# A change to a kernel

A Trainium2 kernel in Tile for eight cores. Each change is traced through the code before it is run; then its result is given, and at the end why.

## The inputs

From the reference program:

~~~python
D_MODEL = 1024
BATCH = 1
SEQ = 256
DEPTH = 2
D_POOL = D_MODEL // 2
POOL_WINDOWS = (2, 4, 8, 16)
N_POOL_GROUPS = len(POOL_WINDOWS)
POOL_GROUP = D_POOL // N_POOL_GROUPS
D_ATTN = D_MODEL // 2
HEAD_DIM = 64
N_HEADS = D_ATTN // HEAD_DIM
DILATED_PATTERNS = ((128, 1), (512, 4), (2048, 16))
Q_BLOCK = 128
D_IN = D_POOL + 3 * D_ATTN
D_FF = 2816
N_EXPERTS = 8
TOP_K = 2
D_FF_EXPERT = 3584
EPS = 1e-6
N_DENSE = (DEPTH + 1) // 2
N_MOE = DEPTH // 2
kernel_name = "hybrid_pool_dilated_attn_moe_block"
_drawn_inputs = setup_float32
def setup_float32(seed: int = 0) -> dict:
    key = jax.random.key(0)
    ks = jax.random.split(key, 20)
    f32 = jnp.float32
    nrm = lambda k, shape, fan_in: jax.random.normal(k, shape, f32) * (fan_in ** -0.5)
    gain = lambda k, shape: 1.0 + 0.05 * jax.random.normal(k, shape, f32)
    return {
        "x": jax.random.normal(ks[0], (BATCH, SEQ, D_MODEL), f32),
        "norm_mix": gain(ks[1], (DEPTH, D_MODEL)),
        "w_in": nrm(ks[2], (DEPTH, D_MODEL, D_IN), D_MODEL),
        "w_pool": nrm(ks[3], (DEPTH, N_POOL_GROUPS, POOL_GROUP, POOL_GROUP), POOL_GROUP),
        "pool_scale": gain(ks[4], (DEPTH, D_POOL)),
        "attn_gain": gain(ks[5], (DEPTH, D_ATTN)),
        "w_out": nrm(ks[6], (DEPTH, D_MODEL, D_MODEL), D_MODEL),
        "norm_ffn": gain(ks[7], (DEPTH, D_MODEL)),
        "ffn_wg": nrm(ks[8], (N_DENSE, D_MODEL, D_FF), D_MODEL),
        "ffn_wu": nrm(ks[9], (N_DENSE, D_MODEL, D_FF), D_MODEL),
        "ffn_wd": nrm(ks[10], (N_DENSE, D_FF, D_MODEL), D_FF),
        "w_router": nrm(ks[11], (N_MOE, D_MODEL, N_EXPERTS), D_MODEL),
        "moe_wg": nrm(ks[12], (N_MOE, N_EXPERTS, D_MODEL, D_FF_EXPERT), D_MODEL),
        "moe_wu": nrm(ks[13], (N_MOE, N_EXPERTS, D_MODEL, D_FF_EXPERT), D_MODEL),
        "moe_wd": nrm(ks[14], (N_MOE, N_EXPERTS, D_FF_EXPERT, D_MODEL), D_FF_EXPERT),
        "final_norm": gain(ks[15], (D_MODEL,)),
    }
def setup_float32(seed=0):
    import zlib
    import numpy as np
    out = dict(_drawn_inputs(seed))
    spreads = {}
    factors = {}
    for name, (base, spread) in spreads.items():
        noise = np.random.default_rng([zlib.crc32(name.encode()), seed]).standard_normal(out[name].shape)
        drawn = base * np.exp(spread * noise) if base else spread * noise
        out[name] = __import__('jax').numpy.asarray(drawn.astype(out[name].dtype))
    for name, factor in factors.items():
        out[name] = (out[name] * factor).astype(out[name].dtype)
    return out
def setup_inputs():
    return {k: jnp.asarray(v).astype(jnp.bfloat16) for k, v in setup_float32(0).items()}
~~~

## The kernel

This version passes the check below. Lines that stand in the diff are not repeated here, as marked.

~~~python
import contextlib
import numpy as np
from concourse import mybir
import concourse.bass as bass
F32 = mybir.dt.float32
I32 = mybir.dt.int32
BF = mybir.dt.bfloat16
ACT = mybir.ActivationFunctionType
ALU = mybir.AluOpType
AX = mybir.AxisListType
# ... lines 11 to 16 stand in the diff
        "norm_ffn": (None, ALL),
        "ffn_wg": (None, None, ALL),
        "ffn_wu": (None, None, ALL),
        "ffn_wd": (None, ALL, None),
        "w_router": (None, ALL, None),
        "moe_wg": (None, ALL, None, None),
        "moe_wu": (None, ALL, None, None),
        "moe_wd": (None, ALL, None, None),
        "final_norm": (ALL,),
    }
def _mask_const():
    q = np.arange(256)[:, None]
    k = np.arange(256)[None, :]
    d = q - k
    c = np.zeros((256, 256))
    for window, dil in ((128, 1), (512, 4), (2048, 16)):
        c += (d >= 0) & (d % dil == 0) & (d // dil <= window // dil)
    m = np.where(c > 0, np.log(np.maximum(c, 1)), -1e30).astype(np.float32)
    return np.ascontiguousarray(m.reshape(2, 128, 256).transpose(1, 0, 2))
def _band_const():
    t = np.arange(256)
    out = np.zeros((8, 256, 256))
    for core in range(8):
        w = (2, 4, 8, 16)[core // 2]
        lo = np.maximum(t + 1 - w, 0)
        cnt = t + 1 - lo
        src = np.arange(256)[:, None]
        out[core] = ((src >= lo[None]) & (src <= t[None])) / cnt[None]
        out[core] -= np.eye(256)
    return np.ascontiguousarray(out.reshape(8, 2, 128, 256).transpose(0, 2, 1, 3)).astype(mybir.dt.np(BF))
def kernel(tc, ins, outs):
    nc = tc.nc
    out = outs[0]
    V, S, T, P = nc.vector, nc.scalar, nc.tensor, nc.gpsimd
    pid = nc.partition_id()
    npb = mybir.dt.np(BF)
    ident_d = nc.inline_tensor(np.eye(128).astype(npb), name="ident_c")
    mask_d = nc.inline_tensor(_mask_const(), name="mask_c")
    band_d = nc.inline_tensor(_band_const(), name="band_c")
    tri_d = nc.inline_tensor(np.triu(np.ones((128, 128)), 1).astype(npb), name="tri_c")
    iota_d = nc.inline_tensor((np.arange(256) - 1000).astype(np.float32), name="iota_c")
# ... lines 58 to 69 stand in the diff
                kw["tag"] = tag
            if bufs:
                kw["bufs"] = bufs
            return (p or main).tile(shape, dt, name=name, **kw)
# ... lines 74 to 113 stand in the diff
        for h in range(4):
            ld(out=fgu[:, 2 * h:2 * h + 2, 0], in_=ins["ffn_wg"][0, 256 * h:256 * h + 256].rearrange("(k p) f -> p k f", p=128))
            ld(out=fgu[:, 2 * h:2 * h + 2, 1], in_=ins["ffn_wu"][0, 256 * h:256 * h + 256].rearrange("(k p) f -> p k f", p=128))
        for h in range(2):
            ld(out=fwd[:, h], in_=ins["ffn_wd"][0, 128 * h:128 * h + 128])
        ld(out=fwd[0:96, 2], in_=ins["ffn_wd"][0, 256:352])
        load_win(1)
        load_mix(1)
        wr = sb([128, 8], BF, "wr")
        ld(out=wr[:], in_=ins["w_router"][0])
        gR = sb([128, 128], BF, "gR")
        ld(out=gR[:], in_=ins["norm_ffn"][1].partition_broadcast(128))
        fnR = sb([128, 128], BF, "fnR")
        ld(out=fnR[:], in_=ins["final_norm"][:].partition_broadcast(128))
        tri = sb([128, 128], BF, "tri")
        ld(out=tri[:], in_=tri_d[:])
        iota = sb([128, 256], F32, "iota")
        ld(out=iota[:], in_=iota_d[:].partition_broadcast(128))
        NG, FG = 7, 512
        wgs, wus = [], []
        for g in range(NG):
            pair = []
            for nm in ("moe_wg", "moe_wu"):
# ... lines 137 to 153 stand in the diff
        onesb = sb([128, 128], BF, "onesb")
# ... lines 155 to 161 stand in the diff
            ssas[nm] = sb([128, 9, c], F32, f"ssa{nm}")
            P.memset(ssas[nm][:, 8:9], EPS)
        def rstd(ssa, c, nm):
            t = sb([128, c], F32, f"rt{nm}", tag="rt", bufs=2)
            V.tensor_reduce(t[:], ssa[:].rearrange("p r c -> p c r"), AX.X, ALU.add)
            rc = sb([128, c], F32, f"rc{nm}", tag="rc", bufs=3)
            P.tensor_tensor(rc[:], t[:], mhalf[:, 0:c], ALU.pow)
# ... lines 169 to 189 stand in the diff
                i2 = cc.remote_dma_broadcast_einops(hT[:], msg[:], remote_sem=cc.sems[1], repeat="R p f -> S p R f")
                cc.wait_inc(cc.sems[0], i1, acquire=[ssa[:, 0:8]])
                cc.wait_inc(cc.sems[1], i2, acquire=[hT[:]])
            return hT, rstd(ssa, 2, nm)
# ... lines 194 to 218 stand in the diff
                T.matmul(p_[:], qT[:, i], kT[:, 0:128 * (i + 1)], start=True, stop=True)
                psc.append(p_)
            pd = ps([128, 256], F32, "pd")
# ... lines 222 to 257 stand in the diff
            T.matmul(po[:, 128:256], vo[:, 0], pT[:, 1], start=True, stop=False)
            T.matmul(po[:, 128:256], vo[:, 1], pT[:, 2], start=False, stop=True)
            V.tensor_scalar(yT[64:128], po[64:128], gyf[64:128, l:l + 1], None, ALU.mult)
            S.activation(sq[64:128], po[64:128], ACT.Square)
# ... lines 262 to 270 stand in the diff
                i2 = cc.remote_dma_broadcast_einops(ssa[:, 0:8], ss[:], remote_sem=cc.sems[1], repeat="R p f -> S p R f")
# ... lines 272 to 278 stand in the diff
                sl = slice(64 * h, 64 * h + 64)
                for j in range(2):
                    for k in range(8):
                        T.matmul(p_[:, j], yA[sl, k, 128 * j:128 * j + 128], wout[l][sl, k], start=(k == 0), stop=(k == 7))
# ... lines 283 to 289 stand in the diff
            rec = sb([128, 8, 2, 128], BF, f"rs{nm}", tag="rs")
            with tc.collective(replica_groups=GROUPS, shared_outs=[rec[:]], sems=1) as cc:
                i1 = cc.remote_dma_broadcast_einops(
# ... lines 293 to 303 stand in the diff
            rh = sb([128, 2], F32, "rh", ep)
            V.tensor_scalar(rh[:], rc[:], 0.5, None, ALU.mult)
            rq = sb([128, 2], F32, "rq", ep)
            V.tensor_tensor(rq[:], rc[:], rh[:], ALU.mult)
            h = sb([128, 2, 352], BF, "hf", ep)
            hfT = sb([128, 3, 2, 128], BF, "hfT", ep)
            ysend = sb([128, 8, 2, 128], BF, "ysf", tag="ysend")
            pgu = []
            for j in range(2):
                pg = ps([128, 352], F32, "pg")
                pu = ps([128, 352], F32, "pu")
                for q, p_ in ((0, pg), (1, pu)):
                    for k in range(8):
                        T.matmul(p_[:], hT[:, k, 128 * j:128 * j + 128], fgu[:, k, q], start=(k == 0), stop=(k == 7))
# ... lines 318 to 324 stand in the diff
                pt = ps([128, 3, 128], BF, "pt")
                for f in range(3):
                    m = (128, 128, 96)[f]
                    T.transpose(pt[0:m, f], h[:, j, 128 * f:128 * f + m], ident[:])
                S.copy(hfT[:, 0:2, j], pt[:, 0:2])
                V.tensor_copy(hfT[0:96, 2, j], pt[0:96, 2])
                for q in range(2):
                    py = ps([128, 512], F32, "py")
                    for f in range(3):
                        m = (128, 128, 96)[f]
                        T.matmul(py[:], hfT[0:m, f, j], fwd[0:m, f, 512 * q:512 * q + 512], start=(f == 0), stop=(f == 2))
                    dst = ysend[:, 4 * q:4 * q + 4, j]
                    src = py[:].rearrange("p (s d) -> p s d", s=4)
                    if q:
                        V.tensor_copy(dst, src)
# ... lines 340 to 371 stand in the diff
            T.matmul(plp[:, j], mT[:, j], wr[:], start=True, stop=True)
        V.tensor_copy(pl[:, :, 0:8], plp[:])
        X = sb([128, 8, 2, 128], BF, "X", tag="rs")
        pla = sb([128, 8, 18], F32, "pla")
        with tc.collective(replica_groups=GROUPS, shared_outs=[X[:], pla[:]], sems=2) as cc:
            i1 = cc.remote_dma_broadcast_einops(X[:].rearrange("p r j d -> p r (j d)"), msg[:].rearrange("p j d -> p (j d)"), remote_sem=cc.sems[0], repeat="R p f -> S p R f")
            i2 = cc.remote_dma_broadcast_einops(pla[:], pl[:].rearrange("p j c -> p (j c)"), remote_sem=cc.sems[1], repeat="R p f -> S p R f")
            cc.wait_inc(cc.sems[0], i1, acquire=[X[:]])
            cc.wait_inc(cc.sems[1], i2, acquire=[pla[:]])
        lg = sb([128, 2, 9], F32, "lg")
        V.tensor_reduce(lg[:].rearrange("p j c -> p (j c)"), pla[:].rearrange("p r c -> p c r"), AX.X, ALU.add)
        me = sb([128, 2], F32, "me")
        V.tensor_scalar(me[:], lg[:, :, 8], EPS, None, ALU.add)
        rc = sb([128, 2], F32, "rce")
        P.tensor_tensor(rc[:], me[:], mhalf[:, 0:2], ALU.pow)
        top = sb([128, 2, 8], F32, "top")
        mk = sb([128, 2, 8], F32, "mk")
# ... lines 389 to 395 stand in the diff
        for j in range(2):
            T.matmul(pcn[:], onesb[:], mo[:, j:j + 1], start=(j == 0), stop=(j == 1))
        prk = ps([128, 2], F32, "prk")
        T.matmul(prk[:, 0:1], tri[:], mo[:, 0:1], start=True, stop=True)
        T.matmul(prk[:, 1:2], tri[:], mo[:, 1:2], start=True, stop=False)
        T.matmul(prk[:, 1:2], onesb[:], mo[:, 0:1], start=False, stop=True)
        cnt = sb([1, 2], I32, "cnt")
        V.tensor_scalar(cnt[:, 0:1], pcn[0:1], 1.0, 128.0, ALU.max, ALU.min)
# ... lines 404 to 475 stand in the diff
        for j in range(2):
            V.tensor_tensor(msg[:, j], x4[:, j], fnR[:], ALU.mult)
        A = sb([128, 8, 2, 128], BF, "A", tag="rs")
        ssa = ssas["o"]
        with tc.collective(replica_groups=GROUPS, shared_outs=[A[:], ssa[:, 0:8]], sems=2) as cc:
            i2 = cc.remote_dma_broadcast_einops(ssa[:, 0:8], ss[:], remote_sem=cc.sems[1], repeat="R p f -> S p R f")
            i1 = cc.remote_dma_broadcast_einops(A[:].rearrange("p r j d -> p r (j d)"), msg[:].rearrange("p j d -> p (j d)"), remote_sem=cc.sems[0], repeat="R p f -> S p R f")
            cc.wait_inc(cc.sems[1], i2, acquire=[ssa[:, 0:8]])
            cc.wait_inc(cc.sems[0], i1, acquire=[A[:]])
# ... lines 485 to 490 stand in the diff
~~~

## The check

Each version is built for the chip and then run in the instruction-level simulator with its race detector on. The run must end, and the outputs must be finite and agree with the reference within bounds. A version can fail by a data race, a semaphore race, a deadlock, NaN or inf, wrong values, a read of memory that it has not written, or a refusal by the build. The simulator fills memory that was never written with NaN and refuses most reads of bytes that still belong to an earlier tile. Tile gives a tile its slot at its first write; tiles of one tag take their slots in the order in which the code first writes them, while other ready work may be reordered; a deadlock over slots is found when the kernel is built.

## Change 1, to the kernel above

~~~diff
--- before.py
+++ after.py
@@ -11,6 +11,7 @@
 ALL = ("core_a", "core_b", "hbm")
 GROUPS = [list(range(8))]
 EPS = 1e-6
+NF = 14
 def input_shard_spec():
     return {
         "w_out": (None, None, ALL),
@@ -58,12 +59,19 @@
     st = contextlib.ExitStack()
     with st:
         main = st.enter_context(tc.sbuf_pool(name="main", bufs=1))
-        psum = st.enter_context(tc.psum_pool(name="ps", bufs=8))
+        psf = st.enter_context(tc.psum_pool(name="psf", bufs=1))
         wst = st.enter_context(tc.sbuf_pool(name="wst", bufs=1))
+        wp = st.enter_context(tc.sbuf_pool(name="work", bufs=1))
         early = st.enter_context(contextlib.ExitStack())
         ep = early.enter_context(tc.sbuf_pool(name="early", bufs=1))
+        pse = st.enter_context(contextlib.ExitStack())
+        cur = [pse.enter_context(tc.psum_pool(name="ps", bufs=7))]
+        junk = psf.tile([128, 512], F32, name="junk")
+        def fill(rhs, n):
+            for _ in range(n):
+                T.matmul(junk[:, 0:rhs.shape[-1]], ident[:], rhs, start=True, stop=True)
         def ps(shape, dt=F32, name="ps"):
-            return psum.tile(shape, dt, name=name, tag="ps")
+            return cur[0].tile(shape, dt, name=name, tag="ps")
         def sb(shape, dt, name, p=None, tag=None, bufs=None):
             kw = {}
             if tag:
@@ -74,40 +82,42 @@
         ld, ld2 = nc.sync.dma_start, nc.scalar.dma_start
         xo = sb([128, 2, 128], BF, "xo", ep)
         ld(out=xo[:], in_=ins["x"][0, :, bass.ds(pid * 128, 128)].rearrange("(j p) d -> p j d", p=128))
+        pv = V.partition_id()
         ident = sb([128, 128], BF, "ident")
         ld2(out=ident[:], in_=ident_d[:])
-        gm = sb([128, 2], BF, "gm", ep)
-        gf = sb([128, 1], BF, "gf", ep)
-        gy = sb([128, 2], BF, "gy", ep)
+        gm = sb([128, 2], BF, "gm", wp)
+        gf = sb([128, 1], BF, "gf", wp)
+        gy = sb([128, 2], BF, "gy", wp)
         with nc.allow_non_contiguous_dma(reason="gain columns"):
-            for l in range(2):
-                ld2(out=gm[:, l:l + 1], in_=ins["norm_mix"][l, bass.ds(pid * 128, 128)].rearrange("(p o) -> p o", o=1))
-            ld2(out=gf[:], in_=ins["norm_ffn"][0].rearrange("(p o) -> p o", o=1))
-            for l in range(2):
-                ld2(out=gy[0:64, l:l + 1], in_=ins["pool_scale"][l, bass.ds(pid * 64, 64)].rearrange("(p o) -> p o", o=1))
-                ld2(out=gy[64:128, l:l + 1], in_=ins["attn_gain"][l, bass.ds(pid * 64, 64)].rearrange("(p o) -> p o", o=1))
+            ld2(out=gm[:], in_=ins["norm_mix"][:, bass.ds(pid * 128, 128)].rearrange("l p -> p l"))
+        def load_gains():
+            with nc.allow_non_contiguous_dma(reason="gain columns"):
+                ld(out=gy[0:64], in_=ins["pool_scale"][:, bass.ds(pid * 64, 64)].rearrange("l p -> p l"))
+                ld(out=gy[64:128], in_=ins["attn_gain"][:, bass.ds(pid * 64, 64)].rearrange("l p -> p l"))
+                ld(out=gf[:], in_=ins["norm_ffn"][0].rearrange("(p o) -> p o", o=1))
         win, wpool, wout = [], [], []
         def load_win(l):
-            w = sb([128, 8, 320], BF, f"win{l}", ep)
+            w = sb([128, 8, 320], BF, f"win{l}", (ep, wp)[l], f"win{l}")
             wi = ins["w_in"][l].rearrange("(k p) c -> p k c", p=128)
             for i in range(3):
                 ld(out=w[:, :, 64 * i:64 * i + 64], in_=wi[:, :, bass.ds(pid * 64 + (512 + 512 * i), 64)])
             ld(out=w[:, :, 192:320], in_=wi[:, :, bass.ds((pid // 2) * 128, 128)])
             win.append(w)
         def load_mix(l):
-            wp = sb([128, 64], BF, f"wpool{l}", ep)
-            ld(out=wp[:], in_=ins["w_pool"][l].rearrange("g c e -> c g e")[:, bass.ds(pid // 2, 1), bass.ds((pid % 2) * 64, 64)].rearrange("c g e -> c (g e)"))
-            wpool.append(wp)
-            w = sb([128, 8, 128], BF, f"wout{l}", ep)
+            wpl = sb([128, 64], BF, f"wpool{l}", wp)
+            ld(out=wpl[:], in_=ins["w_pool"][l].rearrange("g c e -> c g e")[:, bass.ds(pid // 2, 1), bass.ds((pid % 2) * 64, 64)].rearrange("c g e -> c (g e)"))
+            wpool.append(wpl)
+            w = sb([128, 8, 128], BF, f"wout{l}", (ep, wp)[l], f"wout{l}")
             wo = ins["w_out"][l]
             ld(out=w[0:64], in_=wo[0:512].rearrange("(r p) c -> p r c", p=64))
             ld(out=w[64:128], in_=wo[512:1024].rearrange("(r p) c -> p r c", p=64))
             wout.append(w)
-        band = sb([128, 2, 256], BF, "band", ep)
-        mask = sb([128, 2, 256], F32, "mask", ep)
+        band = sb([128, 2, 256], BF, "band", wp, "band")
+        mask = sb([128, 2, 256], F32, "mask", wp, "mask")
         load_win(0)
         ld(out=band[:], in_=band_d[bass.ds(pid, 1)].rearrange("o p j t -> (o p) j t"))
         ld(out=mask[:], in_=mask_d[:])
+        load_gains()
         load_mix(0)
         fgu = sb([128, 8, 2, 352], BF, "fgu", ep)
         fwd = sb([128, 3, 1024], BF, "fwd", ep)
@@ -137,17 +147,28 @@
                 w = wst.tile([128, 8, FG], BF, name=f"{nm}{g}")
                 src = ins[nm][0, 0, :, FG * g:FG * g + FG].rearrange("(k p) f -> p k f", p=128)
                 k0 = 0
-                for kn in (1, 2, 1, 2, 2):
+                for kn in ((1, 1, 2, 1, 1, 2), (1, 1, 1, 2, 1, 1, 1))[g % 2]:
                     ld(out=w[:, k0:k0 + kn], in_=src[:, k0:k0 + kn])
                     k0 += kn
                 pair.append(w)
             wgs.append(pair[0])
             wus.append(pair[1])
-        gmf = sb([128, 2], F32, "gmf", ep)
-        gff = sb([128, 1], F32, "gff", ep)
-        gyf = sb([128, 2], F32, "gyf", ep)
+        wds = []
+        def load_wd(q, gs, p, tag=None, bufs=None):
+            row = wds[q] if len(wds) > q else []
+            for g in gs:
+                w = sb([128, 4, 512], BF, f"wd{q}{g}", p, tag, bufs)
+                for h in range(2):
+                    ld(out=w[:, 2 * h:2 * h + 2], in_=ins["moe_wd"][0, 0, 512 * g + 256 * h:512 * g + 256 * h + 256, 512 * q:512 * q + 512].rearrange("(k p) d -> p k d", p=128))
+                row.append(w)
+            if len(wds) == q:
+                wds.append(row)
+        load_wd(0, range(4), wst)
+        gmf = sb([128, 2], F32, "gmf", wp)
+        gff = sb([128, 1], F32, "gff", wp)
+        gyf = sb([128, 2], F32, "gyf", wp)
         V.tensor_copy(gmf[:], gm[:])
-        bones = sb([128, 2], BF, "bones", ep)
+        bones = sb([128, 2], BF, "bones", wp)
         V.memset(bones[:], 0.0)
         V.memset(bones[0:64, 0:1], 1.0)
         V.memset(bones[64:128, 1:2], 1.0)
@@ -155,7 +176,7 @@
         V.memset(onesb[:], 1.0)
         mhalf = sb([128, 4], F32, "mhalf")
         P.memset(mhalf[:], -0.5)
-        vo = sb([128, 2, 128], BF, "vo", ep)
+        vo = sb([128, 2, 128], BF, "vo", wp)
         P.memset(vo[:], 1.0)
         ssas = {}
         for nm, c in (("m0", 2), ("y0", 4), ("f", 2), ("m1", 2), ("y1", 4), ("o", 2)):
@@ -169,21 +190,23 @@
             return rc
         def sumsq(x, nm):
             ss = sb([128, 2], F32, f"ss{nm}", tag="ss", bufs=2)
-            jk = sb([128, 128], BF, f"jk{nm}", tag="jk", bufs=2)
+            jk = sb([128, 128], BF, f"jk{nm}", tag="jk")
             for j in range(2):
                 S.activation(jk[:], x[:, j], ACT.Square, scale=1.0 / 32, accum_out=ss[:, j:j + 1])
             return ss
         def norm_gather(x, xb, gcol, nm):
+            ss = sumsq(xb or x, nm)
             if xb is None:
                 xb = sb([128, 2, 128], BF, f"xb{nm}", tag="xb", bufs=2)
-                V.tensor_copy(xb[:], x[:])
+                for j in range(2):
+                    V.tensor_copy(xb[:, j], x[:, j])
             tp = ps([128, 2, 128], BF, "tp")
             for j in range(2):
                 T.transpose(tp[:, j], xb[:, j], ident[:])
-            ss = sumsq(x, nm)
-            msg = sb([128, 256], BF, f"msg{nm}", tag="msg", bufs=2)
+            msg = sb([128, 256], BF, f"msg{nm}", tag="msg")
             V.tensor_scalar(msg[:], tp[:].rearrange("p j t -> p (j t)"), gcol, None, ALU.mult)
-            hT = sb([128, 8, 256], BF, f"hT{nm}", ep, tag="hT", bufs=2)
+            fill(msg[:], NF)
+            hT = sb([128, 8, 256], BF, f"hT{nm}", wp, tag="hT", bufs=2)
             ssa = ssas[nm]
             with tc.collective(replica_groups=GROUPS, shared_outs=[hT[:], ssa[:, 0:8]], sems=2) as cc:
                 i1 = cc.remote_dma_broadcast_einops(ssa[:, 0:8], ss[:], remote_sem=cc.sems[0], repeat="R p f -> S p R f")
@@ -194,25 +217,29 @@
         def mixer(l, x, xb):
             hT, rc = norm_gather(x, xb, gmf[:, l:l + 1], f"m{l}")
             W = win[l]
-            pj = [ps([128, 320], F32, "pj") for _ in range(2)]
+            pqk = ps([128, 2, 128], F32, "pqk")
+            pvu = [ps([128, 192], F32, "pvu") for _ in range(2)]
+            qk = sb([128, 2, 128], BF, f"qk{l}", wp, tag="qk")
+            u = sb([128, 2, 128], BF, f"u{l}", wp, tag="u")
             for j in range(2):
                 for k in range(8):
-                    T.matmul(pj[j][:], hT[:, k, 128 * j:128 * j + 128], W[:, k], start=(k == 0), stop=(k == 7))
-            qk = sb([128, 2, 128], BF, f"qk{l}", ep, tag="qk")
-            V.tensor_scalar(qk[:, 0], pj[0][:, 0:128], rc[:, 0:1], None, ALU.mult)
-            S.activation(qk[:, 1], pj[1][:, 0:128], ACT.Copy, scale=rc[:, 1:2])
-            u = sb([128, 2, 128], BF, f"u{l}", ep, tag="u")
-            for j in range(2):
-                S.activation(u[:, j], pj[j][:, 192:320], ACT.Copy, scale=rc[:, j:j + 1])
+                    T.matmul(pqk[:, j], hT[:, k, 128 * j:128 * j + 128], W[:, k, 0:128], start=(k == 0), stop=(k == 7))
+            V.tensor_scalar(qk[:, 0], pqk[:, 0], rc[:, 0:1], None, ALU.mult)
+            S.activation(qk[:, 1], pqk[:, 1], ACT.Copy, scale=rc[:, 1:2])
             ptq = ps([128, 2, 128], BF, "ptq")
             for j in range(2):
-                T.transpose(ptq[:, j], qk[:, j], ident[:])
-            qT = sb([64, 2, 128], BF, f"qT{l}", ep, tag="qT")
-            kT = sb([64, 256], BF, f"kT{l}", ep, tag="kT")
+                for k in range(8):
+                    T.matmul(pvu[j][:], hT[:, k, 128 * j:128 * j + 128], W[:, k, 128:320], start=(k == 0), stop=(k == 7))
+                if j == 0:
+                    for jj in range(2):
+                        T.transpose(ptq[:, jj], qk[:, jj], ident[:])
+            qT = sb([64, 2, 128], BF, f"qT{l}", wp, tag="qT")
+            kT = sb([64, 256], BF, f"kT{l}", wp, tag="kT")
             V.tensor_scalar(qT[:], ptq[0:64], 0.125, None, ALU.mult)
             V.tensor_copy(kT[:], ptq[64:128].rearrange("p j t -> p (j t)"))
             for j in range(2):
-                S.activation(vo[:, j, 64:128], pj[j][:, 128:192], ACT.Copy, scale=rc[:, j:j + 1])
+                S.activation(u[:, j], pvu[j][:, 64:192], ACT.Copy, scale=rc[:, j:j + 1])
+                S.activation(vo[:, j, 64:128], pvu[j][:, 0:64], ACT.Copy, scale=rc[:, j:j + 1])
             psc = []
             for i in range(2):
                 p_ = ps([128, 128 * (i + 1)], F32, "psc")
@@ -222,36 +249,36 @@
             T.matmul(pd[:, 0:128], u[:, 0], band[:, 0, 0:128], start=True, stop=True)
             T.matmul(pd[:, 128:256], u[:, 0], band[:, 0, 128:256], start=True, stop=False)
             T.matmul(pd[:, 128:256], u[:, 1], band[:, 1, 128:256], start=False, stop=True)
-            dT = sb([128, 256], BF, f"dT{l}", ep, tag="dT")
+            dT = sb([128, 256], BF, f"dT{l}", wp, tag="dT")
             S.copy(dT[:], pd[:])
             pz = ps([64, 256], F32, "pz")
             T.matmul(pz[:], wpool[l][:], dT[:], start=True, stop=True)
             pes, nms, dens = [], [], []
             for i in range(2):
                 kk = 128 * (i + 1)
-                s = sb([128, kk], F32, f"s{l}{i}", ep, tag=f"s{i}")
+                s = sb([128, kk], F32, f"s{l}{i}", wp, tag=f"s{i}")
                 V.tensor_tensor(s[:], psc[i][:], mask[:, i, 0:kk], ALU.add)
-                nm = sb([128, 1], F32, f"nm{l}{i}", ep, tag=f"nm{i}")
+                nm = sb([128, 1], F32, f"nm{l}{i}", wp, tag=f"nm{i}")
                 V.tensor_reduce(nm[:], s[:], AX.X, ALU.max, negate=True)
-                pe = sb([128, kk], BF, f"pe{l}{i}", ep, tag=f"pe{i}")
-                den = sb([128, 1], F32, f"den{l}{i}", ep, tag=f"den{i}")
+                pe = sb([128, kk], BF, f"pe{l}{i}", wp, tag=f"pe{i}")
+                den = sb([128, 1], F32, f"den{l}{i}", wp, tag=f"den{i}")
                 S.activation(pe[:], s[:], ACT.Exp, bias=nm[:], accum_out=den[:])
                 pes.append(pe)
                 dens.append(den)
             ptp = ps([128, 3, 128], BF, "ptp")
-            pT = sb([128, 3, 128], BF, f"pT{l}", ep, tag="pT")
+            pT = sb([128, 3, 128], BF, f"pT{l}", wp, tag="pT")
             po = ps([128, 256], F32, "po")
             n = 0
             for i in range(2):
-                rd = sb([128, 1], F32, f"rd{l}{i}", ep, tag=f"rd{i}")
+                rd = sb([128, 1], F32, f"rd{l}{i}", wp, tag=f"rd{i}")
                 V.reciprocal(rd[:], dens[i][:])
                 V.tensor_scalar(pes[i][:], pes[i][:], rd[:], None, ALU.mult)
                 for j in range(i + 1):
                     T.transpose(ptp[:, n + j], pes[i][:, 128 * j:128 * j + 128], ident[:])
                 V.tensor_copy(pT[:, n:n + i + 1], ptp[:, n:n + i + 1])
                 n += i + 1
-            sq = sb([128, 256], BF, f"sqy{l}", ep, tag="sq")
-            yT = sb([128, 256], BF, f"yT{l}", ep, tag="yT")
+            sq = sb([128, 256], BF, f"sqy{l}", wp, tag="sq")
+            yT = sb([128, 256], BF, f"yT{l}", wp, tag="yT")
             S.activation(yT[0:64], pz[:], ACT.Copy, scale=gyf[0:64, l:l + 1])
             S.activation(sq[0:64], pz[:], ACT.Square)
             T.matmul(po[:, 0:128], vo[:, 0], pT[:, 0], start=True, stop=True)
@@ -262,9 +289,10 @@
             pss = ps([128, 2, 2], F32, "pssy")
             for j in range(2):
                 T.matmul(pss[:, j], sq[:, 128 * j:128 * j + 128], bones[:], start=True, stop=True)
+            fill(yT[:], NF)
             ss = sb([128, 4], F32, f"ssy{l}", tag="ssy")
             V.tensor_scalar(ss[:], pss[:].rearrange("p j h -> p (j h)"), 1.0 / 512, None, ALU.mult)
-            yA = sb([128, 8, 256], BF, f"yA{l}", ep, tag="hT", bufs=2)
+            yA = sb([128, 8, 256], BF, f"yA{l}", wp, tag="hT", bufs=2)
             ssa = ssas[f"y{l}"]
             with tc.collective(replica_groups=GROUPS, shared_outs=[yA[:], ssa[:, 0:8]], sems=2) as cc:
                 i1 = cc.remote_dma_broadcast_einops(yA[:], yT[:], remote_sem=cc.sems[0], repeat="R p f -> S p R f")
@@ -272,7 +300,7 @@
                 cc.wait_inc(cc.sems[0], i1, acquire=[yA[:]])
                 cc.wait_inc(cc.sems[1], i2, acquire=[ssa[:, 0:8]])
             rzo = rstd(ssa, 4, f"y{l}")
-            xn = sb([128, 2, 128], F32, f"xn{l}", tag="xn", bufs=3)
+            xn = sb([128, 2, 128], F32, f"xn{l}", tag="xn", bufs=2)
             pzo = []
             for h in range(2):
                 p_ = ps([128, 2, 128], F32, "pzo")
@@ -283,7 +311,6 @@
                 pzo.append(p_)
             for j in range(2):
                 V.scalar_tensor_tensor(xn[:, j], pzo[0][:, j], rzo[:, 2 * j:2 * j + 1], x[:, j], ALU.mult, ALU.add)
-            for j in range(2):
                 V.scalar_tensor_tensor(xn[:, j], pzo[1][:, j], rzo[:, 2 * j + 1:2 * j + 2], xn[:, j], ALU.mult, ALU.add)
             return xn
         def alltoall_sum(ysend, x, nm):
@@ -293,11 +320,13 @@
                     rec[:].rearrange("p r j d -> p r (j d)"), ysend[:].rearrange("p r j d -> p r (j d)"),
                     remote_sem=cc.sems[0], rearrange="R p S f -> S p R f")
                 cc.wait_inc(cc.sems[0], i1, acquire=[rec[:]])
+            fill(ysend[:, 7].rearrange("p j d -> p (j d)"), NF)
             pr = ps([128, 2, 128], F32, "pr")
             for k in range(8):
                 T.matmul(pr[:].rearrange("p j d -> p (j d)"), ident[:], rec[:, k].rearrange("p j d -> p (j d)"), start=(k == 0), stop=(k == 7))
-            xn = sb([128, 2, 128], F32, f"xs{nm}", tag="xn", bufs=3)
-            V.tensor_tensor(xn[:], x[:], pr[:], ALU.add)
+            xn = sb([128, 2, 128], F32, f"xs{nm}", tag="xn", bufs=2)
+            for j in range(2):
+                V.tensor_tensor(xn[:, j], x[:, j], pr[:, j], ALU.add)
             return xn
         def ffn(x):
             hT, rc = norm_gather(x, None, gff[:], "f")
@@ -318,7 +347,7 @@
                 pgu.append((pg, pu))
             for j in range(2):
                 pg, pu = pgu[j]
-                t = sb([128, 352], F32, f"t{j}", ep, tag="tf", bufs=2)
+                t = sb([128, 352], F32, f"t{j}", wp, tag="te")
                 S.activation(t[:], pg[:], ACT.Tanh, scale=rh[:, j:j + 1])
                 V.scalar_tensor_tensor(t[:], t[:], 1.0, pg[:], ALU.add, ALU.mult)
                 V.scalar_tensor_tensor(h[:, j], t[:], rq[:, j:j + 1], pu[:], ALU.mult, ALU.mult)
@@ -340,32 +369,30 @@
                     else:
                         S.copy(dst, src)
             return alltoall_sum(ysend, x, "f")
-        x0 = sb([128, 2, 128], F32, "x0", tag="xn", bufs=3)
+        x0 = sb([128, 2, 128], F32, "x0", tag="xn", bufs=2)
         V.tensor_copy(x0[:], xo[:])
         V.tensor_copy(gyf[:], gy[:])
         V.tensor_copy(gff[:], gf[:])
         x1 = mixer(0, x0, xo)
         x2 = ffn(x1)
+        early.close()
+        lp = st.enter_context(tc.sbuf_pool(name="late", bufs=1, reuse_waits="tile"))
+        load_wd(0, (4, 5, 6), lp)
+        load_wd(1, range(4), lp)
         x3 = mixer(1, x2, None)
-        early.close()
-        lp = st.enter_context(tc.sbuf_pool(name="late", bufs=1))
-        wds = []
-        for f in range(28):
-            if f % 4 == 0:
-                w = lp.tile([128, 4, 1024], BF, name=f"wd{f}")
-                wds.append(w)
-            ld(out=w[:, f % 4], in_=ins["moe_wd"][0, 0, 128 * f:128 * f + 128])
+        load_wd(1, (4, 5), wp, "hT", 2)
+        load_wd(1, (6,), wp, "win1")
         msg = sb([128, 2, 128], BF, "msge", tag="xb", bufs=2)
         for j in range(2):
             V.tensor_tensor(msg[:, j], x3[:, j], gR[:], ALU.mult)
         pl = sb([128, 2, 9], F32, "pl")
-        jk = sb([128, 128], BF, "jke", tag="jk", bufs=2)
+        jk = sb([128, 128], BF, "jke", tag="jk")
         for j in range(2):
             S.activation(jk[:], x3[:, j], ACT.Square, scale=1.0 / 32, accum_out=pl[:, j, 8:9])
         tp = ps([128, 2, 128], BF, "tp")
         for j in range(2):
             T.transpose(tp[:, j], msg[:, j], ident[:])
-        mT = sb([128, 2, 128], BF, "mT", tag="msg", bufs=2)
+        mT = sb([128, 2, 128], BF, "mT", tag="msg")
         V.tensor_copy(mT[:], tp[:])
         plp = ps([128, 2, 8], F32, "plp")
         for j in range(2):
@@ -389,7 +416,6 @@
         for j in range(2):
             V.max(top[:, j], lg[:, j, 0:8])
             V.tensor_scalar(mk[:, j], lg[:, j, 0:8], top[:, j, 1:2], None, ALU.is_ge)
-        pv = V.partition_id()
         mo = sb([128, 2], BF, "mo")
         V.tensor_copy(mo[:], mk[:, :, bass.ds(pv, 1)].rearrange("p j o -> p (j o)"))
         pcn = ps([128, 1], F32, "pcn")
@@ -404,72 +430,99 @@
         V.tensor_copy(cnt[:, 1:2], pcn[0:1])
         rk = sb([128, 2], F32, "rk")
         V.scalar_tensor_tensor(rk[:], mo[:], -1000.0, prk[:], ALU.mult, ALU.add)
-        PO = sb([128, 2, 128], BF, "PO")
-        for j in range(2):
-            V.tensor_scalar(PO[:, j], iota[:, 0:128], rk[:, j:j + 1], rc[:, j:j + 1], ALU.is_equal, ALU.mult)
-        xs = sb([128, 8, 128], BF, "xs")
-        for q in range(2):
-            pxs = ps([128, 4, 128], F32, "pxs")
-            for dd in range(4):
-                for j in range(2):
-                    T.matmul(pxs[:, dd], X[:, 4 * q + dd, j], PO[:, j], start=(j == 0), stop=(j == 1))
-            if q:
-                S.copy(xs[:, 4:8], pxs[:])
-            else:
-                V.tensor_copy(xs[:, 0:4], pxs[:])
-        ln = sb([128, 2], F32, "ln")
-        V.scalar_tensor_tensor(ln[:], top[:, :, 0], -1.0, rc[:], ALU.mult, ALU.mult)
-        ex = sb([128, 2, 8], F32, "ex")
-        for j in range(2):
-            S.activation(ex[:, j], lg[:, j, 0:8], ACT.Exp, scale=rc[:, j:j + 1], bias=ln[:, j:j + 1])
-        V.tensor_tensor(ex[:], ex[:], mk[:], ALU.mult)
-        dn = sb([128, 2], F32, "dn")
-        V.tensor_reduce(dn[:], ex[:], AX.X, ALU.add)
-        V.reciprocal(dn[:], dn[:])
-        go = sb([128, 2], F32, "go")
-        V.scalar_tensor_tensor(go[:], ex[:, :, bass.ds(pv, 1)].rearrange("p j o -> p (j o)"), 0.5, dn[:], ALU.mult, ALU.mult)
-        GO = sb([128, 2, 128], BF, "GO")
-        for j in range(2):
-            V.tensor_scalar(GO[:, j], iota[:, 0:128], rk[:, j:j + 1], go[:, j:j + 1], ALU.is_equal, ALU.mult)
-        ptg = ps([128, 2, 128], BF, "ptg")
-        for j in range(2):
-            T.transpose(ptg[:, j], GO[:, j], ident[:])
-        GT = sb([128, 2, 128], BF, "GT")
-        S.copy(GT[:], ptg[:])
         n = T.value_load(cnt[0:1, 0:1], min_val=1, max_val=128)
         sr = T.shape_register(0)
         T.move_shape([sr], [[(1, n)]])
-        h = sb([128, 28, 128], BF, "h", lp)
-        for g in range(NG):
-            pgu = [ps([128, 4, 128], F32, "pge") for _ in range(2)]
-            for q, W in ((0, wgs[g]), (1, wus[g])):
-                for f in range(4):
-                    for k in range(8):
-                        wt = W[:, k, 128 * f:128 * f + 128]
-                        if k == 0:
-                            T.matmul(pgu[q][:, f], wt, xs[:, k], start=True, stop=False)
+        pse.close()
+        pg_pool = st.enter_context(tc.psum_pool(name="pgp", bufs=1, reuse_waits="tile"))
+        pgt = [[pg_pool.tile([128, 4, 128], F32, name=f"pg{b}{q}") for q in range(2)] for b in range(2)]
+        cur[0] = st.enter_context(tc.psum_pool(name="psl", bufs=3, reuse_waits="tile"))
+        for b in range(2):
+            for q in range(2):
+                (V.memset(pgt[b][q][:], 0.0) if q else S.activation(pgt[b][q][:].rearrange("p f s -> p (f s)"), mask[:].rearrange("p j t -> p (j t)"), ACT.Copy, scale=0.0))
+        ysend = sb([128, 8, 2, 128], BF, "yse", tag="ysend")
+        def moe_chunk(c):
+            def dyn(ap):
+                return ap if c else ap.shape_from_register(sr)
+            io = iota[:, 128 * c:128 * c + 128]
+            PO = sb([128, 2, 128], BF, f"PO{c}", wp, tag="qk")
+            for j in range(2):
+                V.tensor_scalar(PO[:, j], io, rk[:, j:j + 1], rc[:, j:j + 1], ALU.is_equal, ALU.mult)
+            xs = sb([128, 8, 128], BF, f"xse{c}", wp, tag="mask")
+            for q in range(2):
+                pxs = ps([128, 4, 128], F32, "pxs")
+                for dd in range(4):
+                    for j in range(2):
+                        T.matmul(pxs[:, dd], X[:, 4 * q + dd, j], PO[:, j], start=(j == 0), stop=(j == 1))
+                if q:
+                    S.copy(xs[:, 4:8], pxs[:])
+                else:
+                    V.tensor_copy(xs[:, 0:4], pxs[:])
+            if c == 0:
+                ln = sb([128, 2], F32, "ln")
+                V.scalar_tensor_tensor(ln[:], top[:, :, 0], -1.0, rc[:], ALU.mult, ALU.mult)
+                ex = sb([128, 2, 8], F32, "ex")
+                for j in range(2):
+                    S.activation(ex[:, j], lg[:, j, 0:8], ACT.Exp, scale=rc[:, j:j + 1], bias=ln[:, j:j + 1])
+                V.tensor_tensor(ex[:], ex[:], mk[:], ALU.mult)
+                dn = sb([128, 2], F32, "dn")
+                V.tensor_reduce(dn[:], ex[:], AX.X, ALU.add)
+                V.reciprocal(dn[:], dn[:])
+                V.scalar_tensor_tensor(go[:], ex[:, :, bass.ds(pv, 1)].rearrange("p j o -> p (j o)"), 0.5, dn[:], ALU.mult, ALU.mult)
+            GO = sb([128, 2, 128], BF, f"GO{c}", wp, tag="u")
+            for j in range(2):
+                V.tensor_scalar(GO[:, j], io, rk[:, j:j + 1], go[:, j:j + 1], ALU.is_equal, ALU.mult)
+            ptg = ps([128, 2, 128], BF, "ptg")
+            for j in range(2):
+                T.transpose(ptg[:, j], GO[:, j], ident[:])
+            GT = sb([128, 2, 128], BF, f"GT{c}", wp, tag="GT")
+            S.copy(GT[:], ptg[:])
+            hs = []
+            for g in range(NG):
+                pgu = pgt[g % 2]
+                for q, W in ((0, wgs[g]), (1, wus[g])):
+                    for f in range(4):
+                        for k in range(8):
+                            T.matmul(dyn(pgu[q][:, f]), W[:, k, 128 * f:128 * f + 128], dyn(xs[:, k]), start=(k == 0), stop=(k == 7))
+                t = sb([128, 4, 128], F32, f"te{g}", wp, tag="te")
+                S.activation(t[:], pgu[0][:], ACT.Tanh, scale=0.5)
+                V.scalar_tensor_tensor(t[:], t[:], 1.0, pgu[0][:], ALU.add, ALU.mult)
+                h = sb([128, 4, 128], BF, f"he{c}{g}", wp, tag=("band", "s1", "he2", "he3", "he4", "he5", "he6")[g])
+                V.tensor_tensor(h[:], t[:], pgu[1][:], ALU.mult)
+                hs.append(h)
+            yT2 = sb([128, 2, 4, 128], BF, f"yT2{c}", wp, tag="wout1")
+            for q in range(2):
+                pdn = ps([128, 4, 128], F32, "pdn")
+                for d in range(4):
+                    for f in range(28):
+                        wt = wds[q][f // 4][:, f % 4, 128 * d:128 * d + 128]
+                        if f == 0:
+                            T.matmul(pdn[:, d], wt, hs[0][:, 0], start=True, stop=False)
                         else:
-                            T.matmul(pgu[q][:, f].shape_from_register(sr), wt, xs[:, k].shape_from_register(sr), start=False, stop=(k == 7))
-            t = sb([128, 4, 128], F32, f"te{g}", lp, tag="te", bufs=2)
-            S.activation(t[:], pgu[0][:], ACT.Tanh, scale=0.5)
-            V.scalar_tensor_tensor(t[:], t[:], 1.0, pgu[0][:], ALU.add, ALU.mult)
-            V.tensor_tensor(h[:, 4 * g:4 * g + 4], t[:], pgu[1][:], ALU.mult)
-        pys = [ps([128, 512], F32, "pys") for _ in range(2)]
-        for f in range(28):
-            for q in range(2):
-                T.matmul(pys[q][:], h[:, f], wds[f // 4][:, f % 4, 512 * q:512 * q + 512], start=(f == 0), stop=(f == 27))
-        ys = sb([128, 1024], BF, "ys", lp)
-        S.copy(ys[:, 0:512], pys[0][:])
-        V.tensor_copy(ys[:, 512:1024], pys[1][:])
-        ysend = sb([128, 8, 2, 128], BF, "yse", tag="ysend")
-        for j in range(2):
-            for q in range(2):
-                pc = ps([128, 4, 128], F32, "pc")
-                T.matmul(pc[:].rearrange("p s d -> p (s d)"), GT[:, j], ys[:, 512 * q:512 * q + 512], start=True, stop=True)
-                if q:
-                    V.tensor_copy(ysend[:, 4:8, j], pc[:])
-                else:
-                    S.copy(ysend[:, 0:4, j], pc[:])
+                            T.matmul(dyn(pdn[:, d]), wt, dyn(hs[f // 4][:, f % 4]), start=False, stop=(f == 27))
+                S.copy(yT2[:, q, 0:2], pdn[:, 0:2])
+                V.tensor_copy(yT2[:, q, 2:4], pdn[:, 2:4])
+                pys = ps([128, 4, 128], BF, "pys")
+                for d in range(4):
+                    T.transpose(pys[:, d], yT2[:, q, d], ident[:])
+                ys = sb([128, 4, 128], BF, f"ys{c}{q}", wp, tag="ys", bufs=2)
+                S.copy(ys[:, 0:2], pys[:, 0:2])
+                V.tensor_copy(ys[:, 2:4], pys[:, 2:4])
+                for j in range(2):
+                    pc = ps([128, 4, 128], F32, "pc")
+                    T.matmul(pc[:].rearrange("p s d -> p (s d)"), GT[:, j], ys[:].rearrange("p s d -> p (s d)"), start=True, stop=True)
+                    dst = ysend[:, 4 * q:4 * q + 4, j]
+                    if c:
+                        V.tensor_tensor(dst, dst, pc[:], ALU.add)
+                    elif j:
+                        V.tensor_copy(dst, pc[:])
+                    else:
+                        S.copy(dst, pc[:])
+        go = sb([128, 2], F32, "go")
+        moe_chunk(0)
+        total = nc.values_load(cnt[0:1, 1:2], min_val=0, max_val=256)
+        with tc.If(total > 128):
+            moe_chunk(1)
         x4 = alltoall_sum(ysend, x3, "e")
         ss = sumsq(x4, "o")
         msg = sb([128, 2, 128], BF, "msgo", tag="xb", bufs=2)
@@ -485,6 +538,7 @@
         rc = rstd(ssa, 2, "o")
         res = sb([128, 2, 8, 128], BF, "res", tag="ysend")
         V.tensor_scalar(res[:, 0], A[:, :, 0], rc[:, 0:1], None, ALU.mult)
-        S.activation(res[:, 1], A[:, :, 1], ACT.Copy, scale=rc[:, 1:2])
+        S.activation(res[:, 1, 4:8], A[:, 4:8, 1], ACT.Copy, scale=rc[:, 1:2])
+        V.tensor_scalar(res[:, 1, 0:4], A[:, 0:4, 1], rc[:, 1:2], None, ALU.mult)
         for j in range(2):
             (nc.sync, nc.scalar)[j].dma_start(out=out[0, 128 * j:128 * j + 128, :], in_=res[:, j].rearrange("p k d -> p (k d)"))
~~~

### Trace

1. The diff in order.
 - `NF = 14` is added. The PSUM pool `ps` (8) becomes `psf` (1, `junk`) plus `ps` (7) behind `cur[0]`. An SBUF pool `work` (`wp`) opens below `early`, and `fill` is added.
 - `pv` moves up. Gain columns load in fewer DMAs. `win1`, `wout1`, `band`, `mask` and the mixer tiles move to `wp`.
 - MoE weight loads are split differently. `load_wd` is added, with four tiles in `wst`. `jk` and `msg` drop to one slot, `xn` to two.
 - `norm_gather` runs `sumsq` first and adds `fill`. The mixer uses `pqk` and `pvu` instead of `pj`.
 - `early` closes before mixer 1. `late` holds seven `wd` tiles; three more use tags `hT` and `win1`.
 - The MoE becomes `moe_chunk(c)`, with PSUM pools `pgp` and `psl`, dynamic widths, a transposed down projection, and a second chunk under `tc.If`.
 - The final scaling is split over two engines.

2. PSUM count. Before `pse.close()` there are 1 + 7 = 8 banks. Afterwards `junk` holds 1, the four `pgt` names hold 4 and `psl` holds 3, again 8. The largest tile, `[128, 4, 128]` F32, is 2048 bytes, one bank.

3. `fill` writes `junk[:, 0:256]` with `start=True` from a bf16 rhs. Is each rhs written? `msg` is written in full by the tensor_scalar just above. `yT` has rows 0:64 from `pz` and 64:128 from `po`, both before the fill. `ysend[:, 7]` gets both `j` from the `q=1` copies. Nothing reads `junk`, and its writers share one engine.

4. Does anything in mixer 1 still use `early`? `(ep, wp)[l]` gives `wp` for `win1` and `wout1`; gains, `bones`, `vo`, `band`, `mask` and every mixer tile that named `ep` now name `wp`. The tiles left in `ep` are `xo`, `win0`, `wout0`, `fgu`, `fwd`, `rh`, `rq`, `hf` and `hfT`, all finished by `ffn(x1)`. Closed.

5. Mixer columns. `pvu` receives `W[:, k, 128:320]`, so v is 0:64 and u is 64:192, matching the two copies. `pqk[:, 0]` completes its eight steps before `pqk[:, 1]` starts; the Trainium skill's PSUM page says a new first matmul clears bits, not data, so the finished half survives. The `ptq` transposes between the `pvu` groups use another bank.

6. Slots. `xn` with two: x0 in 0, xn0 in 1, xsf in 0 (x0's readers end in mixer 0), xn1 in 1 (x1's last reader is the add making xsf), xse in 0. No tile waits for itself. `hT`: hTm0/0, yA0/1, hTf/0, hTm1/1, yA1/0, then wd14/1 and wd15/0, written after `mixer(1, ...)`. Each size is 4096 bytes. `wd16` needs 4096 of `win1`'s 5120. `msg` and `jk` are used strictly in sequence.

7. `load_wd` indexing. The first call makes `wds[0]` with g 0..3. `(4, 5, 6)` extends it, since `len(wds) == 0` is false. The q=1 call appends `wds[1]`, later extended by 4, 5, 6. Tile g, slot i holds rows 512g+128i, so `wds[q][f // 4][:, f % 4]` is row block f; the last, f=27, is g=6, i=3, rows 3456..3583. The chunks `(1,1,2,1,1,2)` and `(1,1,1,2,1,1,1)` both sum to 8.

8. SBUF bytes per partition, small tiles rounded to 32. `wst`: 14·8192 + 4·4096 = 131072. `late`: 7·4096 = 28672, above `early` at 512+5120+2048+11264+6144+64+1408+1536 = 28096.
 `wp`: weights and constants 5120+256+2048+1024+2048+512, small columns 224+192, `hT` 8192, qk/u/qT/kT/dT 2560, s 1536, pe 768, pT 768, sq and yT 1024, te 2048, GT 512, five `he` 5120, ys 2048, in all 36000.
 `main`: constants 2368, ssas 704, rt/rc/ss 224, jk/xb/msg 1792, ssy 32, xn 2048, rs and ysend 8192, routing tiles about 1216, in all 16576.
 The total is 212320 against about 212,800. It fits by about 500 bytes; the margin is thin and rests on the 32-byte rounding.

9. Dynamic width. `T.matmul(dyn(pgu[q][:, f]), ..., start=(k == 0))` writes only n columns, yet `S.activation(t[:], pgu[0][:], ACT.Tanh, scale=0.5)` reads all 512. Who writes the rest? All four `pgt` tiles are filled: `V.memset(..., 0.0)` for q=1 and a Copy of `mask` with `scale=0.0` for q=0. The mask holds -1e30 or logs, all finite, so the product is ±0. With n=60, columns 60..127 stay 0 through g=0, 3 and 6, and h there is 0. `pdn` starts at full width from `hs[0][:, 0]`, so its tail is zero too; later steps add over n columns.

10. Reused tags in the MoE. `mask` is last read by those Copies, before `xse0` (2048 bytes, equal size). `band` and `s1` are 1024 like `he`; `wout1` is 2048 like `yT2`. The seven `he` tags differ, so `hs` stays live throughout. `go` is bound before `moe_chunk(0)` runs and is written there before `GO`.

11. Down path. `pdn[:, d]` is [d, token]; the transposes give `ys` [token, d], and `GT[:, j]` scatters to 512 outputs for destinations 4q..4q+3. `pys` is bf16, like its input. `psl` rotates pxs, pxs, ptg, pdn, pys, pc, pc over three slots, each read before a fourth is needed. In chunk 1 the add has one PSUM input, which VectorE allows.

12. The branch. Chunk 1 runs only if the count exceeds 128; it rewrites all 128 columns of `pgt` and adds into `ysend`, already fully written by chunk 0. Its selection uses `iota[:, 128:256]`, matching ranks 128..255; unselected tokens have rk ≥ 0 against negative iota. If skipped, chunk 0 covers every selected token.

13. Pool reuse. `pcn`, `prk` and `plp` are read before `pse.close()` in code order, and Tile orders the new tiles; the code of `reuse_waits="tile"` is not printed. Final scaling: VectorE takes r 0:4, ScalarE 4:8, covering all eight.

14. Weighing: no fault was followed to a failure. The riskiest new access is the full-width read of `pgt` after n-wide matmuls, closed by the zero fill of all four tiles. What remains is the margin of about 500 bytes and the pool reuse option. The forecast is that the version passes.

Verdict before the run: it passes the check (chance of passing: 78 in 100).

### Result

The version passed the check.

## Why change 1 passed

A near version deadlocked:

~~~text
concourse.bass_interp.DeadlockException: Deadlock detected!
Tile t0_611 (needed by I-612, InstActivation from kernel.py::353) is waiting for a slot of tag 'te' of pool 'work' (bufs=1); all of that tag's slots are held by iota2_178.
Tile wd16_918 (needed by I-919, InstDMACopy from kernel.py::164) is waiting for a slot of tag 'win1' of pool 'work' (bufs=1); all of that tag's slots are held by win1_160.
If the tiles on a line above must be live at the same time, raise bufs= for their tag or give some of them another tag.
Core 0, ins I-613, InstTensorScalarPtr from kernel.py::354 deadlocked waiting for instruction I-612, InstActivation from kernel.py::353 to complete in instruction I-613
[cut]
~~~

From that version to this one:

~~~diff
--- before.py
+++ after.py
@@ -138,6 +138,4 @@
         tri = sb([128, 128], BF, "tri")
         ld(out=tri[:], in_=tri_d[:])
-        iota2 = sb([128, 512], BF, "iota2", wp, tag="te")
-        V.memset(iota2[:], 0.0)
         iota = sb([128, 256], F32, "iota")
         ld(out=iota[:], in_=iota_d[:].partition_broadcast(128))
@@ -442,5 +440,5 @@
         for b in range(2):
             for q in range(2):
-                (V.memset(pgt[b][q][:], 0.0) if q else S.activation(pgt[b][q][:].rearrange("p f s -> p (f s)"), iota2[:], ACT.Copy, scale=0.0))
+                (V.memset(pgt[b][q][:], 0.0) if q else S.activation(pgt[b][q][:].rearrange("p f s -> p (f s)"), mask[:].rearrange("p j t -> p (j t)"), ACT.Copy, scale=0.0))
         ysend = sb([128, 8, 2, 128], BF, "yse", tag="ysend")
         def moe_chunk(c):
~~~

The place that could most easily have broken is the zero fill of `pgt`. The gate and up matmuls write only n columns, while the Tanh reads 512, so every `pgt` bank needs a full finite write first. For q=0 that is `S.activation(..., mask[:]..., ACT.Copy, scale=0.0)`.

Its source must stay live until then without holding a one-slot tag that earlier work needs. `mask` meets this. It is read in both mixers and last in this Copy, and the only other tiles of tag `mask` are the `xse` tiles, first written later in the code. `mask` holds logs or -1e30, all finite, and 2048 bytes cover the 512 columns.

The near version used `iota2` under tag `te` instead. It was written during loading and read only by this late Copy, but the next `te` tile is `ffn`'s `t`, far earlier than the Copy. The message says so: t0_611 waits for `te`, held by iota2_178. The release needs the Copy, and the Copy's `pgt` banks come after `pse.close()`, likely behind `ffn`'s own tiles. That closes the cycle.

The wd16 line is likely a consequence: win1_160's last readers are in mixer 1, which needs `ffn`'s output. That load also stands in the passing version, where mixer 1 finishes and frees the slot. The rule is Tile's slot order by first write. Tile found the deadlock while building, so no program reached a chip.

The trace in hindsight. The forecast was right. Steps 9 and 10 decided it: all four `pgt` tiles receive a full finite write, and "`mask` is last read by those Copies, before `xse0`". The recount agrees: `mask` and `xse` are 2048 bytes each, and the byte total is 131072 + 28672 + 36000 + 16576 = 212320.

Tag `te` was only sized in step 8, not walked; it holds `t0` and `t1`, then the `te` tiles in code order, each with readers ahead of the next. Step 13 rested on `reuse_waits="tile"`, whose code is not printed. The pass settles that doubt and the thin SBUF margin for the build and the simulator; a chip run is not run.

To carry over. When a change takes a constant source for a late instruction from a one-slot tag, list that tag's tiles in order of first write and check that the source's last read comes before the next tile's first write.
